# A change to a kernel

A Trainium2 kernel in raw Bass for eight cores. Each change is traced through the code before it is run; then its result is given, and at the end why.

## The inputs

From the reference program:

~~~python
D_MODEL = 1024
BATCH = 1
SEQ = 512
DEPTH = 1
N_META = 16
CHUNK = 64
PAD = CHUNK - N_META
M_HEADS = 4
R_HEADS = 4
HEAD_DIM = D_MODEL // (M_HEADS + R_HEADS)
M_WIDTH = M_HEADS * HEAD_DIM
R_WIDTH = R_HEADS * HEAD_DIM
MIX_WIDTH = M_WIDTH + R_WIDTH
PROJ_WIDTH = 4 * M_WIDTH + 4 * R_WIDTH + 2 * M_HEADS
PEER_HEADS = 8
PEER_KEYS = 128
PEER_EXPERTS = PEER_KEYS * PEER_KEYS
PEER_TOPK = 16
PEER_QDIM = 256
PEER_TOKEN_BLOCK = 256
ROPE_BASE = 10000.0
EPS = 1e-6
kernel_name = "hymba_mlstm_retnet_peer_block"
F32 = jnp.float32
_drawn_inputs = setup_inputs
def setup_inputs(seed: int = 0) -> dict:
    key = jax.random.key(seed)
    ks = jax.random.split(key, 16)
    nrm = jax.random.normal
    x = nrm(ks[0], (BATCH, SEQ, D_MODEL), F32)
    meta_tokens = nrm(ks[1], (N_META, D_MODEL), F32)
    norm1_w = 1.0 + 0.01 * nrm(ks[2], (DEPTH, D_MODEL), F32)
    w_in = nrm(ks[3], (DEPTH, D_MODEL, PROJ_WIDTH), F32) * D_MODEL ** -0.5
    i_bias = 0.1 * nrm(ks[4], (DEPTH, M_HEADS), F32)
    f_bias = jnp.linspace(3.0, 6.0, M_HEADS, dtype=F32)[None, :] + 0.01 * nrm(ks[5], (DEPTH, M_HEADS), F32)
    gate_bias = jnp.concatenate([i_bias, f_bias], axis=-1)
    m_norm_w = 1.0 + 0.01 * nrm(ks[6], (DEPTH, M_WIDTH), F32)
    r_norm_w = 1.0 + 0.01 * nrm(ks[7], (DEPTH, R_WIDTH), F32)
    w_out = nrm(ks[8], (DEPTH, MIX_WIDTH, D_MODEL), F32) * MIX_WIDTH ** -0.5
    norm2_w = 1.0 + 0.01 * nrm(ks[9], (DEPTH, D_MODEL), F32)
    peer_w_query = nrm(ks[10], (DEPTH, D_MODEL, PEER_HEADS * PEER_QDIM), F32) * D_MODEL ** -0.5
    peer_sub_keys = nrm(ks[11], (DEPTH, 2, PEER_KEYS, PEER_QDIM // 2), F32) * (PEER_QDIM // 2) ** -0.5
    peer_w_down = nrm(ks[12], (DEPTH, PEER_EXPERTS, D_MODEL), F32) * D_MODEL ** -0.5
    peer_w_up = nrm(ks[13], (DEPTH, PEER_EXPERTS, D_MODEL), F32) * PEER_HEADS ** -0.5
    final_norm_w = 1.0 + 0.01 * nrm(ks[14], (D_MODEL,), F32)
    return {"x": x, "meta_tokens": meta_tokens, "norm1_w": norm1_w, "w_in": w_in,
            "gate_bias": gate_bias, "m_norm_w": m_norm_w, "r_norm_w": r_norm_w, "w_out": w_out,
            "norm2_w": norm2_w, "peer_w_query": peer_w_query, "peer_sub_keys": peer_sub_keys,
            "peer_w_down": peer_w_down, "peer_w_up": peer_w_up, "final_norm_w": final_norm_w}
def setup_inputs(seed=0):
    import zlib
    import numpy as np
    out = dict(_drawn_inputs(seed))
    spreads = {}
    factors = {'m_norm_w': 23.843, 'r_norm_w': 41.726, 'norm2_w': 21.29, 'final_norm_w': 33.123}
    for name, (base, spread) in spreads.items():
        noise = np.random.default_rng([zlib.crc32(name.encode()), seed]).standard_normal(out[name].shape)
        drawn = base * np.exp(spread * noise) if base else spread * noise
        out[name] = __import__('jax').numpy.asarray(drawn.astype(out[name].dtype))
    for name, factor in factors.items():
        out[name] = (out[name] * factor).astype(out[name].dtype)
    return out
~~~

## The kernel

This version passes the check below. Parts that the changes do not touch are left out, as marked.

~~~python
import math
from contextlib import ExitStack
import concourse.bass as bass
from concourse import mybir
F32 = mybir.dt.float32
F32R = mybir.dt.float32r
F16 = mybir.dt.float16
BF16 = mybir.dt.bfloat16
U32 = mybir.dt.uint32
ALU = mybir.AluOpType
ACT = mybir.ActivationFunctionType
AX = mybir.AxisListType
CORES = 8
P = 128
D = 1024
KD = D // P
SEQ = 512
META = 16
PAD = 16
TOK = PAD + META + SEQ
NQ = SEQ // CORES
MH, RH = 4, 4
NH = MH + RH
HQ = MH * NQ
PH = 8
PAIRS = PH // 2
TOPK = 16
# ... lines 28 to 30 left out
SCALE = P ** -0.5
SMALL = 32
ROWS = [SMALL, P, P, P, P]
KT = len(ROWS)
T0 = [sum(ROWS[:t]) for t in range(KT)]
assert T0[-1] + ROWS[-1] == TOK
OWN = slice(TOK - NQ, TOK)
OWN0 = TOK - NQ - T0[-1]
# ... lines 39 to 46 stand in the diff
G_ROWS = 2 * F_ROW
G_FIRST = TOK // 2
RING = 8
B_Q = 0
B_KM = B_Q + KD + 1
B_KR_LAST = B_KM + MH
B_KR = [B_KM - 1] + list(range(B_KR_LAST, B_KR_LAST + RH - 1))
B_O = B_KR_LAST + RH - 1
B_V = B_O + KD
B_WO = B_V + NH
B_PQ = B_WO + NH
B_END = B_PQ + 4 * PAIRS
# ... lines 59 to 72 stand in the diff
def blocks_used(b):
    return b + 1 if b < B_KM else b if b < B_KR_LAST else b + 1 - RH
def ring_use(b):
    if b < B_V:
# ... lines 77 to 81 left out
def mixer_peer_kernel(nc, x_keys, x_own_in, w_blocks, w_gates, gate_bias, head_gain_in, gain1_in, gain2_in, final_gain,
                      keys_in, consts_in, gate_consts, rope_in, ret_in, w_experts, out):
    ctx = ExitStack()
    with ctx:
        def sb(name, shape, dt=F32, scope=ctx):
            return scope.enter_context(nc.sbuf_tensor(name, shape, dt))
        def sem(name):
            return ctx.enter_context(nc.semaphore(name))
        def share_place(name, *groups):
            made, most = [], 0
            for group in groups:
                with ExitStack() as region:
                    made += [sb(n, shape, dt, region) for n, shape, dt in group]
                most = max(most, sum(math.prod(shape[1:]) * (2 if dt in (F16, BF16) else 4) for n, shape, dt in group))
            sb(name, [P, -(-most // 4)])
            return made
        raw = sb("raw", [P, RING, D])
        ident = sb("ident", [P, P])
        one_row = sb("one_row", [1, P])
        consts = sb("consts", [P, C_END])
# ... lines 102 to 105 left out
        xt_h, xt_l, wv = share_place("xt_place", [("xt_h", [P, KD, TOK], F32R), ("xt_l", [P, KD, TOK], F32R)],
# ... lines 107 to 110 left out
        with ExitStack() as mixer_rows:
            xn_h = sb("xn_h", [P, KT, D], F32R, mixer_rows)
            xn_l = sb("xn_l", [P, KT, D], F32R, mixer_rows)
            with ExitStack() as region:
                xf = sb("xf", [P, KT, D], scope=region)
                gain_row = sb("gain_row", [1, D], scope=region)
                junk = sb("junk", [P, D], scope=region)
                wg = sb("wg", [P, KD, G_ROWS], scope=region)
                wg_split = sb("wg_split", [P, KD, 2, G_ROWS], F32R, region)
            with ExitStack() as region:
                krot = sb("krot", [P, 2, TOK], scope=region)
# ... lines 122 to 128 stand in the diff
                pm_l = sb("pm_l", [P, KT, HQ], F32R, region)
        with ExitStack() as region:
            rows = sb("rows", [P, GRING, 2, D], scope=region)
        pq_early = []
# ... lines 133 to 137 left out
        qp_h, qp_l, paT, gmask, diag, junk2, query_rows, qx, sc = share_place(
# ... lines 139 to 149 left out
        eidx = sb("eidx", [P, PAIRS, TOPK], U32)
        dist = sb("dist", [P, PAIRS, TOPK])
        expd = sb("expd", [P, PAIRS, TOPK])
        den = sb("den", [P, PAIRS, 2])
# ... lines 154 to 174 stand in the diff
        hstat = sb("hstat", [P, 2, 4, 2])
        rden = sb("rden", [P, 2])
        ps = ctx.enter_context(nc.psum_tensor("ps", [P, 8, 512], F32))
        x_loaded = [sem(f"x_loaded{t}") for t in range(KT)]
        w_loaded = [sem(f"w_loaded{u}") for u in range(RING)]
        gathered = [sem(f"gathered{s}") for s in range(GRING)]
        first_loaded, wg_loaded, const_loaded, rope_loaded, table_loaded = (
            sem(n) for n in ("first_loaded", "wg_loaded", "const_loaded", "rope_loaded", "table_loaded"))
        res_loaded, stored = sem("res_loaded"), sem("stored")
        ident_ready, gain_spread = sem("ident_ready"), sem("gain_spread")
        pq_loaded = [sem(f"pq_loaded{i}") for i in range(PAIRS)]
        q_rows_ready, q_tr = sem("q_rows_ready"), sem("q_tr")
        wv_loaded = [sem(f"wv_loaded{g}") for g in range(2)]
# ... lines 188 to 199 stand in the diff
        y_done = sem("y_done")
        query_read, q_turned, doubled, hg_doubled = (sem(n) for n in ("query_read", "q_turned", "doubled", "hg_doubled"))
        best_routed, qx_ready, sc_done, sc_ready, sc_used = (sem(n) for n in ("best_routed", "qx_ready", "sc_done", "sc_ready", "sc_used"))
        dist_ready, exp_ready, routed, dotted, gated, diag_ready, added = (
            sem(n) for n in ("dist_ready", "exp_ready", "routed", "dotted", "gated", "diag_ready", "added"))
        h_squared, h_summed, y_squared, y_summed, f_r, f_dve = (
            sem(n) for n in ("h_squared", "h_summed", "y_squared", "y_summed", "f_r", "f_dve"))
        block = ctx.enter_context(nc.Block())
        def per_head(ap):
            return ap.rearrange("p (h q) -> p h q", q=NQ)
# ... lines 210 to 215 left out
        def tile_cols(t):
            return slice(T0[t], T0[t] + ROWS[t])
# ... lines 218 to 223 left out
        def pair(j):
            return slice(j * P, (j + 1) * P)
        def token_half(n):
            return xt2[:, 2 * n:2 * n + 2, :, :].rearrange("p j a q -> p (j a q)"), ps[:, 1 + 2 * n, 0:2 * P]
        def turned_query(i, half):
            at = (2 + i % 2) * P
            return ps[:, 2 + half, at:at + P]
# ... lines 231 to 236 stand in the diff
        def _(sp):
            def load_block(b):
                n = ring_use(b)
                if n >= RING:
                    before = RINGED[n - RING]
                    if before in B_KR:
                        sp.wait_ge(k_lo, B_KR.index(before) + 1)
# ... lines 244 to 264 left out
            sp.dma_start(consts[:, :], consts_in).then_inc(const_loaded, 16)
            sp.dma_start(gconst[:, :], gate_consts).then_inc(const_loaded, 16)
            for b in range(B_KM, B_KR_LAST):
                load_block(b)
# ... lines 269 to 275 stand in the diff
            for b in range(B_O + 1, B_V):
                load_block(b)
            sp.wait_ge(k_done, RH)
            for h in range(NH):
                sp.dma_start(wv[:, h, :], w_blocks[B_V + h, :, :]).then_inc(wv_loaded[h // MH], 16)
            sp.dma_start(h_res[:, :], x_own_in).then_inc(res_loaded, 16)
            sp.dma_start(gain2[:, :], gain2_in).then_inc(res_loaded, 16)
            sp.dma_start(fgain[:, :], final_gain).then_inc(res_loaded, 16)
            for b in range(B_WO, B_PQ):
                load_block(b)
# ... lines 286 to 293 stand in the diff
            sp.wait_ge(pa_done, 2 * (KD // 2))
            load_queries(1)
            sp.wait_ge(w_used, blocks_used(B_WO - 1))
            load_queries(3)
            sp.wait_ge(f_dve, 1)
            sp.dma_start(out[:, 0:512], hg[0:NQ, 0:512]).then_inc(stored, 16)
            sp.wait_ge(stored, 32)
        @block.gpsimd
        def _(pool):
            def split_low(h):
                pool.wait_ge(k_hi, h + 1)
                nc.gpsimd.tensor_tensor(wk_l[:, h % 2, :], raw[:, ring_use(B_KR[h]) % RING, :], wk_h[:, h % 2, :].bitcast(F32),
                                        ALU.subtract).then_inc(k_lo, 1)
            nc.gpsimd.memset(one_row[:, :], 1.0).then_inc(ident_ready, 1)
            nc.gpsimd.memset(ident[:, :], 1.0).then_inc(ident_ready, 1)
            for n, way in enumerate((1, -1)):
                pool.wait_ge(ident_ready, n + 2)
                nc.gpsimd.affine_select(out=ident[:, :], in_=ident[:, :], compare_op=ALU.is_ge, fill=0.0, base=0,
# ... lines 312 to 323 stand in the diff
                i, k = divmod(n, TOPK)
                if n == 0:
                    pool.wait_ge(best_routed, 1)
                if n == 1 or (n and k % TOP8 == 0):
                    pool.wait_ge(routed, 2 * i + k // TOP8 + 1)
                if 2 * n == PQ_SLOT[1]:
                    pool.wait_ge(w_used, blocks_used(B_PQ + 7))
# ... lines 331 to 336 left out
        def _(act):
            own = [0]
            def link(ins):
                own[0] += 1
                ins.then_inc(act_step, 1)
                act.wait_ge(act_step, own[0])
# ... lines 343 to 356 left out
            def high_rows(n):
                t = NORM_OF[n]
                act.wait_ge(nt_xn, n + 1)
                if t == 0:
                    nc.scalar.copy(xn_h[SECOND_ROWS, t, :], xf[FIRST_ROWS, t, :])
                nc.scalar.copy(xn_h[0:ROWS[t], t, :], xf[0:ROWS[t], t, :]).then_inc(xn_hi, 1)
            def split_high(h):
                b = ring_use(B_KR[h])
                act.wait_ge(w_loaded[b % RING], 16 * (b // RING + 1))
                if h >= 2:
                    act.wait_ge(k_done, h - 1)
                nc.scalar.copy(wk_h[:, h % 2, :], raw[:, b % RING, :]).then_inc(k_hi, 1)
# ... lines 369 to 379 left out
            high_xt(2)
            token_rstd(4)
            high_xt(3)
# ... lines 383 to 415 stand in the diff
                nc.scalar.copy(*weighted_bank(g, b)).then_inc(pa_ready, 1)
            def head_rstd(g):
                act.wait_ge(mean_ready, g + 1)
                for j in range(2):
                    last = nc.scalar.activation(hsq[:, g, pair(j)], hx[:, g, pair(j)], ACT.Square, bias=hstat[:, g, 1, j:j + 1],
                                                accum_out=hstat[:, g, 2, j:j + 1])
                link(last)
                link(nc.scalar.activation(hstat[:, g, 2, :], hstat[:, g, 2, :], ACT.Ln, bias=EPS, scale=1.0 / P))
                nc.scalar.activation(hstat[:, g, 3, :], hstat[:, g, 2, :], ACT.Exp, scale=-0.5).then_inc(hr_ready, 1)
# ... lines 425 to 447 stand in the diff
                act.wait_ge(w_used, blocks_used(B_PQ + 4 * i + 3))
                nc.scalar.copy(query_rows[:, i % 2, :], ps[:, 4 + i % 2, 0:2 * P]).then_inc(query_read, 1)
                for half in range(2):
                    act.wait_ge(q_turned, 2 * i + half + 1)
                    nc.scalar.copy(qx[:, i % 2, half * P:(half + 1) * P], turned_query(i, half)).then_inc(qx_ready, 1)
# ... lines 453 to 501 left out
        def _(dve):
# ... lines 503 to 508 left out
            def link(ins):
                step(ins)
                behind()
# ... lines 512 to 533 left out
            low_xt(2)
            norm_rows(4)
            low_xt(3)
# ... lines 537 to 542 stand in the diff
            dve.wait_ge(const_loaded, 32)
            g_parts = ((slice(0, G_FIRST), 6), (slice(G_FIRST, TOK), 7))
            for dst, bank in g_parts:
                for gate, row in ((gf, F_ROW), (gi, 0)):
                    part = slice(row, row + MH)
                    last = nc.vector.tensor_scalar(gate[:, dst], ps[part, bank, 0:dst.stop - dst.start], gb[part, :], None, ALU.add)
            link(last)
            for dst, bank in g_parts:
                for gate, row in ((gf, F_ROW), (gi, 0)):
                    part = slice(G_ROWS + row, G_ROWS + row + MH)
                    last = nc.vector.tensor_tensor(gate[:, dst], gate[:, dst], ps[part, bank, 0:dst.stop - dst.start], ALU.add)
            link(last)
            nc.vector.scalar_tensor_tensor(gt, gf, -1.0, gf, ALU.mult, ALU.min).then_inc(g_an, 1)
            link(nc.vector.memset(one, 1.0))
            dve.wait_ge(g_ln, 1)
            link(nc.vector.scalar_tensor_tensor(gf, gf, 0.0, gt, ALU.min, ALU.subtract))
            link(nc.vector.tensor_tensor(gf, gf, live, ALU.mult))
            link(nc.vector.tensor_tensor_scan(gt, one, gf, 0.0, ALU.mult, ALU.add))
# ... lines 561 to 567 stand in the diff
                dve.wait_ge(qp_hi, b + 1)
                nc.vector.tensor_tensor(two_tiles(qp_l, b), ps[:, QP_BANK + b, :], two_tiles(qp_h, b).bitcast(F32), ALU.subtract).then_inc(qp_lo, 1)
            def turn_keys(h):
# ... lines 571 to 579 stand in the diff
                link(nc.vector.tensor_tensor(halves(krot[:, slot, :]), src, halves(rope[:, 0, :]), ALU.mult))
# ... lines 581 to 600 stand in the diff
            for src, dst in ((high, low), (low, high)):
                nc.vector.tensor_tensor(per_head(tmp[dst, 0, :]), per_head(qT[src, 1, :]),
                                        rope[src, 1, OWN].unsqueeze(1).broadcast_to([P // 2, RH, NQ]), ALU.mult)
# ... lines 604 to 621 stand in the diff
                    values = ps[:, V_BANK[g], pair(j)]
                    scale, by = (rden[:, j:j + 1], og[:, 0, pair(j)]) if g == 0 else (1.0, consts[:, C_ONE:C_ONE + P])
                    last = nc.vector.scalar_tensor_tensor(hx[:, g, pair(j)], values, scale, by, ALU.mult, ALU.mult, accum_out=hstat[:, g, 0, j:j + 1])
                link(last)
                nc.vector.tensor_scalar(hstat[:, g, 1, :], hstat[:, g, 0, :], -1.0 / P, None, ALU.mult).then_inc(mean_ready, 1)
                dve.wait_ge(mean_ready, g + 1)
                for j in range(2):
                    scale = head_gain[:, 0, pair(j)] if g == 0 else og[:, 1, pair(j)]
                    last = nc.vector.scalar_tensor_tensor(tmp[:, g, pair(j)], hx[:, g, pair(j)], hstat[:, g, 1, j:j + 1], scale, ALU.add, ALU.mult)
                step(last)
            def head_outputs(g):
                dve.wait_ge(hr_ready, g + 1)
# ... lines 634 to 660 stand in the diff
            head_outputs(1)
            dve.wait_ge(res_loaded, 48)
            dve.wait_ge(w_used, blocks_used(B_PQ - 1))
            for half in range(2):
                cols = slice(half * 2 * P, (half + 1) * 2 * P)
                nc.vector.tensor_tensor(h_gained[:, cols], ps[:, 0, cols], gain2[:, cols], ALU.mult).then_inc(hg_ready, 1)
# ... lines 667 to 752 left out
        def _(pe):
            def three(out_ap, stat, mov, first=True, last=True):
                for i, (s_, m_) in enumerate(((stat[0], mov[0]), (stat[0], mov[1]), (stat[1], mov[0]))):
                    ins = nc.tensor.matmul(out_ap, s_, m_, start=first and i == 0, stop=last and i == 2)
                return ins
            def block_of(b):
# ... lines 759 to 762 left out
                if b >= B_PQ:
                    i, part = divmod(b - B_PQ, 4)
# ... lines 765 to 768 left out
            def own_columns_times(b0, bank, ks):
                for k in ks:
                    w = block_of(b0 + k)
                    for half in range(2):
                        ins = nc.tensor.matmul(column_tile(bank, half), xq[:, k, :], w[:, half * 512:(half + 1) * 512], start=k == 0, stop=k == KD - 1)
                    ins.then_inc(w_used, 1)
# ... lines 775 to 803 left out
            pe.wait_ge(wg_lo, 1)
            pe.wait_ge(nt_lo, KT)
            for bank, cols in ((6, slice(0, G_FIRST)), (7, slice(G_FIRST, TOK))):
                for k in range(KD):
                    for n, part in enumerate((xt_h, xt_l)):
# ... lines 809 to 825 stand in the diff
            ins.then_inc(q_tr, 1)
            retention_keys(0)
# ... lines 828 to 887 stand in the diff
                        pe.wait_ge(*before[k])
                    w = slice(k * P, (k + 1) * P)
                    at = (k % 2) * HQ
                    out_ap = ps[:, PX_BANKS[g][k // 2], at:at + HQ]
                    nc.tensor.matmul(out_ap, xn_h[STACK, 0, w], p_h[STACK, 0, :], start=True, stop=False)
                    for t in range(1, KT):
                        ins = three(out_ap, (xn_h[:, t, w], xn_l[:, t, w]), (p_h[:, t, :], p_l[:, t, :]), False, t == KT - 1)
                    if k % 2 == 1:
                        ins.then_inc(pa_done, 1)
# ... lines 897 to 907 left out
            def turn_heads(g):
                pe.wait_ge(yn_ready, g + 1)
                for j in range(2):
                    ins = nc.tensor.transpose(ps[:, Y_BANK, g * HQ + j * P:g * HQ + (j + 1) * P], tmp[:, g, pair(j)], ident[:, :])
                ins.then_inc(y_tr, 1)
            def residual(bank):
                for half in range(2):
# ... lines 915 to 930 stand in the diff
            turn_heads(0)
            pe.wait_ge(res_loaded, 48)
            residual(0)
# ... lines 934 to 976 left out
            for half in range(2):
                part = slice(half * NQ, (half + 1) * NQ)
# ... lines 979 to 987 left out
            for n in range(PAIRS * TOPK):
                last = n == PAIRS * TOPK - 1
# ... lines 990 to 995 left out
            nc.tensor.matmul(ps[:, 7, 0:1], consts[:, C_MASK:C_MASK + 2 * NQ], sums[:, KT + 2:KT + 3], start=True, stop=True).then_inc(y_summed, 1)
def shape_constants(np):
    f32 = np.float32
    consts = np.zeros((P, C_END), f32)
    half = P // 2
    consts[:, C_ONE:C_ONE + P] = 1.0
# ... lines 1002 to 1013 stand in the diff
        front = PAD + NQ * (CORES - 1 - c)
        g = np.zeros((MH, TOK + MH * P), f32)
        g[:, front:TOK] = 1.0
        for h in range(MH):
            g[h, TOK + h * P:TOK + (h + 1) * P] = 1.0
        gate_consts.append(g)
        pos = (np.arange(TOK) - front).astype(f32)
        ang = np.tile((pos[None, :] * inv[:, None]).astype(f32).astype(np.float64), (2, 1))
# ... lines 1022 to 1028 stand in the diff
    import concourse.bacc as bacc
    from concourse.bass_utils import run_bass_kernel_spmd
    def columns(w):
        w = np.asarray(w)
# ... lines 1033 to 1040 left out
    part = [w_in0[:, n * MH * P:(n + 1) * MH * P] for n in range(8)]
# ... lines 1042 to 1047 left out
    consts, ret, gate_consts, rope = shape_constants(np)
# ... lines 1049 to 1079 left out
~~~

## The check

Each version is built for the chip and then run in the instruction-level simulator with its race detector on. The run must end, and the outputs must be finite and agree with the reference within bounds. A version can fail by a data race, a semaphore race, a deadlock, NaN or inf, wrong values, a read of memory that it has not written, or a refusal by the build. The simulator fills memory that was never written with NaN and refuses most reads of bytes that still belong to an earlier tile. The race detector takes semaphore waits and drains, with what follows from them, as order. Queue order serves between TensorE's matmuls and transposes, except in the row-tile case below; on another engine it does not order a compute instruction's write after an earlier compute instruction's read, whatever the distance. It also counts as data races, when nothing orders them, two engines on one PSUM bank and 32-partition quadrant, reads included; two matmuls from different row tiles of one tiling mode into one bank and quadrant; and two Pool instructions in which different Q7 cores both read or both write the same 16 partitions, the cores being counted from each operand's start partition. A wait on an engine's compute instruction covers its earlier compute instructions. Most reads of SBUF or PSUM bytes last written under another tensor's name are refused, padding included.

## Change 1, to the kernel above

~~~diff
--- before.py
+++ after.py
@@ -39,8 +39,12 @@
 FIRST_ROWS, SECOND_ROWS, THIRD_ROWS = (slice(n * SMALL, (n + 1) * SMALL) for n in range(3))
 STACK = slice(0, 3 * SMALL)
 BIG = slice(1, KT)
-S_AT = [(7, 0), (4, 0), (4, HQ), (5, 0), (5, HQ)]
-S_ORDER = [1, 2, 3, 4, 0]
+S_BANK = [4, 6]
+U_BANK = [0, 2]
+OWN_AT = 288
+R_BANK = [4, 0]
+TURN_BANK = 6
+TURN_SMALL = 4
 KHALF = TOK // 2
 NORM_OF = [KT - 1] + list(range(KT - 1))
 F_ROW = 32
@@ -59,14 +63,15 @@
 C_ONE = 0
 C_MASK = P
 C_IOTA = C_MASK + 2 * NQ
-C_END = C_IOTA + TOPK
+C_PAST = C_IOTA + TOPK
+C_END = C_PAST + NQ
 GRING = 9
 DRING = 4
 QP_BANK = 4
-PX_BANKS = [[0, 1, 2, 3], [4, 5, 7, 3]]
-O_BANK = 6
+PX_BANKS = [[2, 3, 0, 1], [5, 7, 6, 4]]
+O_BANK = 5
 V_BANK = [2, 1]
-Y_BANK = 6
+Y_BANK = 3
 PQ_SLOT = [14, 10]
 def gather_at(i, k):
     return i * TOPK + k
@@ -122,7 +127,7 @@
                 pr_h = sb("pr_h", [P, KT, HQ], F32R, region)
                 pr_l = sb("pr_l", [P, KT, HQ], F32R, region)
                 kshift = sb("kshift", [P, 2, TOK], scope=region)
-                prob = sb("prob", [P, KT, HQ], scope=region)
+                prob = sb("prob", [P, 2, TOK], scope=region)
                 with ExitStack() as inner:
                     g_rows = sb("g_rows", [MH, 4, TOK], scope=inner)
                 pm_h = sb("pm_h", [P, KT, HQ], F32R, region)
@@ -154,21 +159,21 @@
         dots = sb("dots", [P, PAIRS, TOPK])
         acts = sb("acts", [P, PAIRS, TOPK])
         gates = sb("gates", [P, PAIRS, TOPK])
-        gconst, ret, sc_rest, cand, cand_rest, eq, pick = share_place(
-            "ret_place", [("gconst", [MH, TOK + MH * P], F32)], [("ret", [P, KT, HQ], F32)],
+        gconst, sc_rest, cand, cand_rest, eq, pick = share_place(
+            "gconst_place", [("gconst", [MH, TOK + MH * P], F32)],
             [("sc_rest", [P, 2, NKEY], F32), ("cand", [P, TOPK, TOPK], F32), ("cand_rest", [P, TOPK * TOPK], F32),
              ("eq", [P, 2, 2 * TOP8, TOPK], F16), ("pick", [P, 2, 2 * TOP8, TOPK], F16)])
         rope, xt2, y = share_place("rope_place", [("rope", [P, 2, TOK], F32)], [("xt2", [P, KD // 2, 2, NQ], F32), ("y", [P, NH, NQ], F32)])
         xq = sb("xq", [P, KD, NQ])
-        ones_r = sb("ones_r", [P, P], F32R)
+        ret = sb("ret", [P, 2, TOK])
         gb = sb("gb", [G_ROWS, 1])
         own_rows = sb("own_rows", [MH, 2, NQ])
-        u_col = sb("u_col", [P, KT, MH])
+        own_col = sb("own_col", [P, 4])
         qT = sb("qT", [P, 2, HQ])
         qrot = sb("qrot", [P, HQ])
         tmp = sb("tmp", [P, 2, HQ])
-        floor_bc = sb("floor_bc", [P, HQ])
-        hden = sb("hden", [P, HQ])
+        hsum = sb("hsum", [P, 2])
+        hden = sb("hden", [P, 2])
         og = sb("og", [P, 2, HQ])
         hx = sb("hx", [P, 2, HQ])
         hsq = sb("hsq", [P, 2, HQ])
@@ -188,12 +193,12 @@
         w_used, k_hi, k_lo, k_done, k_turned = (sem(n) for n in ("w_used", "k_hi", "k_lo", "k_done", "k_turned"))
         act_step, dve_step = sem("act_step"), sem("dve_step")
         nt_r, nt_xn, nt_tr, nt_hi, nt_lo, own_xn, own_tr, xq_act, xq_dve, xn_hi, xn_split = (sem(n) for n in ("nt_r", "nt_xn", "nt_tr", "nt_hi", "nt_lo", "own_xn", "own_tr", "xq_act", "xq_dve", "xn_hi", "xn_split"))
-        wg_hi, wg_lo, g_mm, g_an, g_ln, g_u, g_fl, bc_done = (sem(n) for n in ("wg_hi", "wg_lo", "g_mm", "g_an", "g_ln", "g_u", "g_fl", "bc_done"))
-        ones_ready, d_pre, d_exp, d_mask, floor_ready = (sem(n) for n in ("ones_ready", "d_pre", "d_exp", "d_mask", "floor_ready"))
+        wg_hi, wg_lo, g_mm, g_an, g_ln, g_u = (sem(n) for n in ("wg_hi", "wg_lo", "g_mm", "g_an", "g_ln", "g_u"))
+        u_done, d_exp, floor_ready, qr_done, qr_ready = (sem(n) for n in ("u_done", "d_exp", "floor_ready", "qr_done", "qr_ready"))
         q_ready, qp_done, qp_hi, qp_lo, rot_ready = (sem(n) for n in ("q_ready", "qp_done", "qp_hi", "qp_lo", "rot_ready"))
-        s_done, p_ready, p_hi, p_lo, sr_done, pr_ready, pr_hi, pr_lo = (sem(n) for n in ("s_done", "p_ready", "p_hi", "p_lo", "sr_done", "pr_ready", "pr_hi", "pr_lo"))
-        den_done, den_read, den_ready, den_turned, pa_done, pa_ready = (
-            sem(n) for n in ("den_done", "den_read", "den_ready", "den_turned", "pa_done", "pa_ready"))
+        s_done, p_ready, p_turned, p_hi, p_lo, sr_done, pr_ready, pr_turned, pr_hi, pr_lo = (
+            sem(n) for n in ("s_done", "p_ready", "p_turned", "p_hi", "p_lo", "sr_done", "pr_ready", "pr_turned", "pr_hi", "pr_lo"))
+        pa_done, pa_ready = sem("pa_done"), sem("pa_ready")
         o_ready, mean_ready, hr_ready, yn_ready, y_tr, y_ready = (
             sem(n) for n in ("o_ready", "mean_ready", "hr_ready", "yn_ready", "y_tr", "y_ready"))
         hg_ready, h_ready, n2_tr, xt2_first, xt2_second = (sem(n) for n in ("hg_ready", "h_ready", "n2_tr", "xt2_first", "xt2_second"))
@@ -231,6 +236,13 @@
         def column_tile(bank, half):
             return ps[half * NQ:(half + 1) * NQ, bank, :]
         q_rows = hx[:, :, :].rearrange("p g n -> p (g n)")
+        query_part = [ap[:, :, :].rearrange("p g n -> p (g n)") for ap in (hx, tmp, hsq, og)]
+        def halves(ap):
+            return ap.rearrange("p (c n) -> p c n", c=2)
+        def both(bank):
+            return ps[:, bank:bank + 2, 0:KHALF]
+        turned_big = ps[:, TURN_BANK:TURN_BANK + 2, :].rearrange("p b (t n) -> p (b t) n", n=HQ)
+        turned_small = ps[FIRST_ROWS, TURN_SMALL, 0:HQ]
         def two_tiles(ap, b):
             return ap[:, 2 * b:2 * b + 2, :].rearrange("p k n -> p (k n)")
         @block.sync
@@ -269,7 +281,6 @@
             sp.dma_start(rope[:, :, :], rope_in).then_inc(rope_loaded, 16)
             for b in range(B_KR_LAST, B_O + 1):
                 load_block(b)
-            sp.wait_ge(bc_done, 1)
             sp.dma_start(ret[:, :, :], ret_in).then_inc(table_loaded, 16)
             sp.dma_start(head_gain[:, :, :], head_gain_in).then_inc(table_loaded, 16)
             sp.dma_start(keys_t[:, :, :], keys_in).then_inc(table_loaded, 16)
@@ -286,8 +297,7 @@
             def load_queries(i):
                 for n in range(4):
                     sp.dma_start(query_place(i)[:, n, :], w_blocks[B_PQ + 4 * i + n, :, :]).then_inc(pq_loaded[i], 16)
-            sp.wait_ge(den_done, 1)
-            sp.wait_ge(pr_lo, 2)
+            sp.wait_ge(pa_done, KD // 2)
             load_queries(0)
             sp.wait_ge(w_used, blocks_used(B_V + MH - 1))
             load_queries(2)
@@ -312,12 +322,6 @@
                                         pattern=[[way, P]], channel_multiplier=-way).then_inc(ident_ready, 1)
             split_low(0)
             split_low(1)
-            pool.wait_ge(const_loaded, 32)
-            nc.gpsimd.tensor_copy(ones_r[:, :], consts[:, C_ONE:C_ONE + P]).then_inc(ones_ready, 1)
-            pool.wait_ge(d_exp, 2)
-            last = prob[:, KT - 1, :]
-            nc.gpsimd.affine_select(out=per_head(last), in_=per_head(last), compare_op=ALU.is_ge, fill=0.0, base=OWN0,
-                                    pattern=[[0, MH], [1, NQ]], channel_multiplier=-1).then_inc(d_mask, 1)
             split_low(2)
             split_low(3)
             for n in range(PAIRS * TOPK):
@@ -383,33 +387,40 @@
             act.wait_ge(wg_loaded, 32)
             nc.scalar.copy(wg_split[:, :, 0, :], wg[:, :, :]).then_inc(wg_hi, 1)
             high_xt(4)
+            for n in range(3):
+                high_rows(n)
             act.wait_ge(w_used, KD)
             nc.scalar.copy(q_rows, ps[:, 4, :]).then_inc(q_rows_ready, 1)
             split_high(0)
-            high_rows(0)
+            high_rows(3)
+            high_rows(4)
             act.wait_ge(q_tr, 1)
             nc.scalar.copy(qT[:, :, :].rearrange("p g (h q) -> p h g q", q=NQ), ps[:, 5, :].rearrange("p (h g q) -> p h g q", g=2, q=NQ)).then_inc(q_ready, 1)
-            for n in range(1, KT):
-                high_rows(n)
+            split_high(1)
             act.wait_ge(g_an, 1)
             link(nc.scalar.activation(g_rows[:, 2, :], g_rows[:, 2, :], ACT.Exp))
             nc.scalar.activation(g_rows[:, 2, :], g_rows[:, 2, :], ACT.Ln, bias=1.0).then_inc(g_ln, 1)
-            split_high(1)
+            for b in range(4):
+                act.wait_ge(qr_done, b + 1)
+                nc.scalar.copy(query_part[b], ps[:, QP_BANK + b, :]).then_inc(qr_ready, 1)
             for b in range(4):
                 high_qp(b)
-            act.wait_ge(g_u, 1)
-            nc.scalar.activation(own_rows[:, 1, :], own_rows[:, 1, :], ACT.Exp, scale=-1.0).then_inc(g_fl, 1)
-            act.wait_ge(bc_done, 1)
-            nc.scalar.copy(floor_bc[:, :], ps[:, 6, HQ:2 * HQ]).then_inc(floor_ready, 1)
-            act.wait_ge(d_pre, 1)
-            nc.scalar.activation(prob[:, BIG, :], prob[:, BIG, :], ACT.Exp, scale=-1.0).then_inc(d_exp, 1)
-            nc.scalar.activation(prob[FIRST_ROWS, 0, :], prob[FIRST_ROWS, 0, :], ACT.Exp, scale=-1.0).then_inc(d_exp, 1)
-            def high_probs(dst, ready, done):
-                act.wait_ge(ready, 1)
-                nc.scalar.copy(dst[:, BIG, :], prob[:, BIG, :]).then_inc(done, 1)
-                act.wait_ge(ready, 2)
+            split_high(2)
+            def decay(j):
+                act.wait_ge(u_done, j + 1)
+                if j == 0:
+                    act.wait_ge(xn_split, KT)
+                nc.scalar.activation(halves(prob[:, j, :]), both(U_BANK[j]), ACT.Exp, bias=own_col[:, j:j + 1]).then_inc(d_exp, 1)
+            act.wait_ge(u_done, 1)
+            link(nc.scalar.copy(own_col[:, 0:2], ps[:, 1, OWN_AT:OWN_AT + 2]))
+            decay(0)
+            nc.scalar.activation(own_col[:, 2:4], ps[:, 1, OWN_AT + 2:OWN_AT + 4], ACT.Exp, scale=-1.0).then_inc(floor_ready, 1)
+            decay(1)
+            def high_probs(dst, turned, done):
+                act.wait_ge(turned, 1)
+                nc.scalar.copy(dst[:, BIG, :], turned_big).then_inc(done, 1)
                 for part in (THIRD_ROWS, FIRST_ROWS):
-                    ins = nc.scalar.copy(dst[part, 0, :], prob[FIRST_ROWS, 0, :])
+                    ins = nc.scalar.copy(dst[part, 0, :], turned_small)
                 ins.then_inc(done, 1)
             def read_weighted(g, b):
                 act.wait_ge(pa_done, 4 * g + b + 1)
@@ -425,23 +436,22 @@
             def read_heads(g):
                 act.wait_ge(y_tr, g + 1)
                 nc.scalar.copy(y[:, g * MH:(g + 1) * MH, :].rearrange("p h q -> p (h q)"), ps[:, Y_BANK, g * HQ:(g + 1) * HQ]).then_inc(y_ready, 1)
-            split_high(2)
-            high_probs(pm_h, p_ready, p_hi)
             split_high(3)
+            high_probs(pm_h, p_turned, p_hi)
             act.wait_ge(w_used, blocks_used(B_V - 1))
             nc.scalar.activation(og[:, :, :].rearrange("p g n -> p (g n)"), ps[:, O_BANK, :], ACT.Exp, scale=-1.0)
             nc.scalar.copy(tmp[:, 1, :], ps[:, O_BANK, HQ:2 * HQ]).then_inc(o_ready, 1)
-            high_probs(pr_h, pr_ready, pr_hi)
-            for b in range(KD // 2):
-                read_weighted(0, b)
-            act.wait_ge(den_done, 1)
-            nc.scalar.activation(hden[:, :], ps[:, 0, 0:HQ], ACT.Abs).then_inc(den_read, 1)
+            read_weighted(0, 0)
+            read_weighted(0, 1)
+            high_probs(pr_h, pr_turned, pr_hi)
+            read_weighted(0, 2)
+            read_weighted(0, 3)
             read_weighted(1, 0)
             head_rstd(0)
             read_weighted(1, 1)
-            read_heads(0)
             read_weighted(1, 2)
             read_weighted(1, 3)
+            read_heads(0)
             head_rstd(1)
             read_heads(1)
             def read_query(i):
@@ -537,6 +547,11 @@
             dve.wait_ge(wg_hi, 1)
             nc.vector.tensor_tensor(wg_split[:, :, 1, :], wg[:, :, :], wg_split[:, :, 0, :].bitcast(F32), ALU.subtract).then_inc(wg_lo, 1)
             low_xt(4)
+            for n, t in enumerate(NORM_OF):
+                r = ROWS[t]
+                dve.wait_ge(xn_hi, n + 1)
+                low_rows = xn_h[THIRD_ROWS, t, :] if t == 0 else xn_l[:, t, :]
+                nc.vector.tensor_tensor(low_rows, xf[0:r, t, :], xn_h[0:r, t, :].bitcast(F32), ALU.subtract).then_inc(xn_split, 1)
             gi, gf, gt, one = (g_rows[:, n, :] for n in range(4))
             live = gconst[:, 0:TOK]
             dve.wait_ge(g_mm, 1)
@@ -561,7 +576,7 @@
             link(nc.vector.tensor_tensor(gi, gi, gt, ALU.subtract))
             link(nc.vector.tensor_tensor(gi, gi, live, ALU.mult))
             link(nc.vector.tensor_tensor_scan(gf, one, gi, 0.0, ALU.mult, ALU.max))
-            nc.vector.tensor_copy(own_rows[:, 0, :], gf[:, OWN])
+            nc.vector.tensor_scalar(own_rows[:, 0, :], gf[:, OWN], -1.0, None, ALU.mult)
             nc.vector.tensor_tensor(own_rows[:, 1, :], gf[:, OWN], gt[:, OWN], ALU.add).then_inc(g_u, 1)
             low, high = slice(0, P // 2), slice(P // 2, P)
             def low_qp(b):
@@ -571,9 +586,7 @@
                 slot = h % 2
                 dve.wait_ge(k_done, h + 1)
                 if h >= 2:
-                    dve.wait_ge(sr_done, h - 1)
-                def halves(ap):
-                    return ap.rearrange("p (c n) -> p c n", c=2)
+                    dve.wait_ge(sr_done, 1)
                 src = ps[:, 2 * slot:2 * slot + 2, 0:KHALF]
                 for a, b in ((high, low), (low, high)):
                     nc.vector.tensor_tensor(halves(kshift[b, slot, :]), src[a], halves(rope[a, 1, :]), ALU.mult)
@@ -581,20 +594,6 @@
                 nc.vector.tensor_tensor(krot[:, slot, :], krot[:, slot, :], kshift[:, slot, :], ALU.add).then_inc(k_turned, 1)
             for b in range(4):
                 low_qp(b)
-            for n, t in enumerate(NORM_OF):
-                r = ROWS[t]
-                dve.wait_ge(xn_hi, n + 1)
-                low_rows = xn_h[THIRD_ROWS, t, :] if t == 0 else xn_l[:, t, :]
-                nc.vector.tensor_tensor(low_rows, xf[0:r, t, :], xn_h[0:r, t, :].bitcast(F32), ALU.subtract).then_inc(xn_split, 1)
-            dve.wait_ge(floor_ready, 1)
-            nc.vector.tensor_copy(u_col[FIRST_ROWS, 0, :], ps[FIRST_ROWS, 7, HQ:HQ + MH])
-            link(nc.vector.tensor_copy(u_col[:, BIG, :].rearrange("p t h -> p (t h)"), ps[:, 7, HQ + MH:HQ + KT * MH]))
-            dve.wait_ge(xn_split, KT)
-            for t in range(KT):
-                r = ROWS[t]
-                last = nc.vector.tensor_tensor(per_head(prob[0:r, t, :]), per_head(ps[0:r, 6, 0:HQ]),
-                                               u_col[0:r, t, :].unsqueeze(2).broadcast_to([r, MH, NQ]), ALU.subtract)
-            last.then_inc(d_pre, 1)
             dve.wait_ge(rope_loaded, 16)
             turn_keys(0)
             dve.wait_ge(q_ready, 1)
@@ -604,18 +603,21 @@
             link(nc.vector.tensor_tensor(per_head(qrot[:, :]), per_head(qT[:, 1, :]), rope[:, 0, OWN].unsqueeze(1).broadcast_to([P, RH, NQ]), ALU.mult))
             nc.vector.tensor_tensor(qrot[:, :], qrot[:, :], tmp[:, 0, :], ALU.add).then_inc(rot_ready, 1)
             turn_keys(1)
-            def weigh_scores(weights, ready):
-                for t in S_ORDER:
-                    bank, at = S_AT[t]
-                    r = ROWS[t]
-                    ins = nc.vector.scalar_tensor_tensor(prob[0:r, t, :], ps[0:r, bank, at:at + HQ], SCALE, weights[0:r, t, :], ALU.mult, ALU.mult)
-                    if t in (KT - 1, 0):
-                        ins.then_inc(ready, 1)
+            past = consts[:, C_PAST:C_PAST + NQ]
+            def weigh_memory(j):
+                dve.wait_ge(d_exp, j + 1)
+                link(nc.vector.tensor_tensor(prob[:, j, OWN], prob[:, j, OWN], past, ALU.mult))
+                dve.wait_ge(s_done, j + 1)
+                nc.vector.scalar_tensor_tensor(halves(prob[:, j, :]), both(S_BANK[j]), SCALE, halves(prob[:, j, :]), ALU.mult, ALU.mult,
+                                               accum_out=hsum[:, j:j + 1]).then_inc(p_ready, 1)
+            def weigh_retention(j):
+                dve.wait_ge(sr_done, j + 1)
+                nc.vector.scalar_tensor_tensor(halves(ret[:, j, :]), both(R_BANK[j]), SCALE, halves(ret[:, j, :]), ALU.mult, ALU.mult).then_inc(pr_ready, 1)
             def low_probs(dst_h, dst_l, done_h, done_l):
                 dve.wait_ge(done_h, 1)
-                nc.vector.tensor_tensor(dst_l[:, BIG, :], prob[:, BIG, :], dst_h[:, BIG, :].bitcast(F32), ALU.subtract).then_inc(done_l, 1)
+                nc.vector.tensor_tensor(dst_l[:, BIG, :], turned_big, dst_h[:, BIG, :].bitcast(F32), ALU.subtract).then_inc(done_l, 1)
                 dve.wait_ge(done_h, 2)
-                nc.vector.tensor_tensor(dst_h[SECOND_ROWS, 0, :], prob[FIRST_ROWS, 0, :], dst_h[FIRST_ROWS, 0, :].bitcast(F32), ALU.subtract).then_inc(done_l, 1)
+                nc.vector.tensor_tensor(dst_h[SECOND_ROWS, 0, :], turned_small, dst_h[FIRST_ROWS, 0, :].bitcast(F32), ALU.subtract).then_inc(done_l, 1)
             def head_sums(g):
                 dve.wait_ge(w_used, blocks_used(B_V + MH * (g + 1) - 1))
                 for j in range(2):
@@ -634,27 +636,25 @@
                 behind()
                 nc.vector.tensor_tensor(by_pair(tmp[:, g, :]), by_pair(tmp[:, g, :]), hstat[:, g, 3, :].unsqueeze(2).broadcast_to([P, 2, P]),
                                         ALU.mult).then_inc(yn_ready, 1)
-            dve.wait_ge(s_done, KT)
-            dve.wait_ge(d_exp, 2)
-            dve.wait_ge(d_mask, 1)
-            weigh_scores(prob, p_ready)
+            weigh_memory(0)
+            weigh_memory(1)
+            dve.wait_ge(table_loaded, 48)
+            weigh_retention(0)
+            turn_keys(2)
+            dve.wait_ge(floor_ready, 1)
+            dve.wait_ge(p_ready, 2)
+            link(nc.vector.scalar_tensor_tensor(hden[:, :], hsum[:, :], -1.0, hsum[:, :], ALU.mult, ALU.max))
+            link(nc.vector.tensor_tensor(hden[:, :], hden[:, :], own_col[:, 2:4], ALU.max))
+            link(nc.vector.reciprocal(rden[:, :], hden[:, :]))
             low_probs(pm_h, pm_l, p_hi, p_lo)
-            for h in range(2, RH):
-                turn_keys(h)
-            dve.wait_ge(table_loaded, 48)
-            dve.wait_ge(sr_done, RH)
-            dve.wait_ge(p_lo, 2)
-            weigh_scores(ret, pr_ready)
-            low_probs(pr_h, pr_l, pr_hi, pr_lo)
+            turn_keys(3)
+            weigh_retention(1)
             dve.wait_ge(o_ready, 1)
             link(nc.vector.tensor_scalar(og[:, :, :], og[:, :, :], 1.0, None, ALU.add))
             link(nc.vector.reciprocal(og[:, :, :], og[:, :, :]))
             link(nc.vector.tensor_tensor(og[:, 1, :], og[:, 1, :], tmp[:, 1, :], ALU.mult))
             link(nc.vector.tensor_tensor(og[:, 1, :], og[:, 1, :], head_gain[:, 1, :], ALU.mult))
-            dve.wait_ge(den_read, 1)
-            nc.vector.tensor_tensor(hden[:, :], hden[:, :], floor_bc[:, :], ALU.max).then_inc(den_ready, 1)
-            dve.wait_ge(den_turned, 1)
-            link(nc.vector.reciprocal(rden[:, :], ps[:, 0, HQ:HQ + 2]))
+            low_probs(pr_h, pr_l, pr_hi, pr_lo)
             head_sums(0)
             head_outputs(0)
             head_sums(1)
@@ -809,17 +809,19 @@
                         ins = nc.tensor.matmul(ps[0:2 * G_ROWS, bank, 0:cols.stop - cols.start], wg_split[:, k, :, :].rearrange("p a g -> p (a g)"),
                                                part[:, k, cols], start=k == n == 0, stop=k == KD - 1 and n == 1)
             ins.then_inc(g_mm, 1)
-            def retention_keys(h):
+            def retention_keys(h, cs=range(2)):
                 pe.wait_ge(k_lo, h + 1)
                 if h >= 2:
                     pe.wait_ge(k_turned, h - 1)
-                for c in range(2):
+                    pe.wait_ge(d_exp, h - 1)
+                for c in cs:
                     cols = slice(c * KHALF, (c + 1) * KHALF)
                     for k in range(KD):
                         w = slice(k * P, (k + 1) * P)
                         ins = three(ps[:, 2 * (h % 2) + c, 0:KHALF], (wk_h[:, h % 2, w], wk_l[:, h % 2, w]), (xt_h[:, k, cols], xt_l[:, k, cols]),
                                     k == 0, k == KD - 1)
-                ins.then_inc(k_done, 1)
+                if cs[-1] == 1:
+                    ins.then_inc(k_done, 1)
             pe.wait_ge(q_rows_ready, 1)
             for h in range(MH):
                 ins = nc.tensor.transpose(ps[:, 5, h * P:(h + 1) * P], q_rows[:, h * P:(h + 1) * P], ident[:, :])
@@ -828,60 +830,77 @@
             turned = [block_of(B_KM + h) for h in range(MH)]
             pe.wait_ge(q_ready, 1)
             pe.wait_ge(g_an, 1)
+            for j in range(2):
+                for half in range(2):
+                    for odd in range(2):
+                        h = 2 * j + odd
+                        ins = nc.tensor.matmul(column_tile(QP_BANK + 2 * j + half, odd), qT[:, 0, h * NQ:(h + 1) * NQ], turned[h][:, half * 512:(half + 1) * 512],
+                                               start=True, stop=True)
+                    ins.then_inc(qr_done, 1)
+            retention_keys(1, range(0, 1))
+            pe.wait_ge(qr_done, 4)
+            pe.sem_inc(w_used, MH)
+            pe.wait_ge(qr_ready, 4)
             for k in range(KD):
-                for h in range(MH):
-                    at = (k % 2) * HQ + h * NQ
-                    ins = nc.tensor.matmul(ps[:, QP_BANK + k // 2, at:at + NQ], turned[h][:, k * P:(k + 1) * P], qT[:, 0, h * NQ:(h + 1) * NQ],
-                                           start=True, stop=True)
+                for j in range(2):
+                    at = (k % 2) * HQ + j * P
+                    part, in_part = query_part[2 * j + k // 4], slice(k % 4 * P, (k % 4 + 1) * P)
+                    ins = nc.tensor.transpose(ps[:, QP_BANK + k // 2, at:at + P], part[:, in_part], ident[:, :])
                 if k % 2 == 1:
                     ins.then_inc(qp_done, 1)
-            pe.wait_ge(qp_done, KD // 2)
-            pe.sem_inc(w_used, MH)
-            retention_keys(1)
-            pe.wait_ge(g_u, 1)
+            retention_keys(1, range(1, 2))
+            def memory_scores(j):
+                for c in range(2):
+                    cols = slice(c * KHALF, (c + 1) * KHALF)
+                    for k in range(KD):
+                        ins = three(ps[:, S_BANK[j] + c, 0:KHALF], (qp_h[:, k, pair(j)], qp_l[:, k, pair(j)]), (xt_h[:, k, cols], xt_l[:, k, cols]),
+                                    k == 0, k == KD - 1)
+                ins.then_inc(s_done, 1)
+            def spread_gates(j):
+                pe.wait_ge(k_turned, j + 1)
+                if j == 0:
+                    pe.wait_ge(g_u, 1)
+                    for odd in range(2):
+                        part = slice(odd * NQ, (odd + 1) * NQ)
+                        for n in range(2):
+                            at = OWN_AT + 2 * n
+                            nc.tensor.matmul(ps[part, 1, at:at + 2], own_rows[:, n, :], ident[0:MH, odd:MH:2], start=True, stop=True)
+                at = TOK + 2 * j * P + NQ
+                for c in range(2):
+                    ins = nc.tensor.matmul(ps[:, U_BANK[j] + c, 0:KHALF], gconst[:, at:at + P], g_rows[:, 0, c * KHALF:(c + 1) * KHALF], start=True, stop=True)
+                ins.then_inc(u_done, 1)
+            def retention_scores(j):
+                if j == 0:
+                    pe.wait_ge(rot_ready, 1)
+                    pe.wait_ge(p_ready, 1)
+                else:
+                    pe.wait_ge(k_turned, RH)
+                for c in range(2):
+                    for odd in range(2):
+                        h = 2 * j + odd
+                        ins = nc.tensor.matmul(ps[odd * NQ:(odd + 1) * NQ, R_BANK[j] + c, 0:KHALF], qrot[:, h * NQ:(h + 1) * NQ],
+                                               krot[:, odd, c * KHALF:(c + 1) * KHALF], start=True, stop=True)
+                ins.then_inc(sr_done, 1)
+            def turn_probs(rows_of, turned_done):
+                for t in range(KT):
+                    for j in range(2):
+                        out_ap = turned_small[:, pair(j)] if t == 0 else turned_big[:, t - 1, pair(j)]
+                        ins = nc.tensor.transpose(out_ap, rows_of[:, j, tile_cols(t)], ident[:, :])
+                ins.then_inc(turned_done, 1)
             pe.wait_ge(const_loaded, 32)
             pe.wait_ge(qp_lo, 4)
-            for t in range(KT):
-                nc.tensor.transpose(ps[0:ROWS[t], 7, HQ + t * MH:HQ + (t + 1) * MH], g_rows[:, 0, tile_cols(t)], ident[0:MH, 0:MH])
-            pe.wait_ge(g_fl, 1)
-            for n in range(2):
-                for h in range(MH):
-                    at = n * HQ + h * NQ
-                    ins = nc.tensor.matmul(ps[:, 6, at:at + NQ], gconst[:, TOK + h * P:TOK + (h + 1) * P], own_rows[:, n, :], start=True, stop=True)
-            ins.then_inc(bc_done, 1)
-            for t in S_ORDER:
-                if t == 0:
-                    pe.wait_ge(d_pre, 1)
-                bank, at = S_AT[t]
-                cols = tile_cols(t)
-                for k in range(KD):
-                    ins = three(ps[0:ROWS[t], bank, at:at + HQ], (xt_h[:, k, cols], xt_l[:, k, cols]), (qp_h[:, k, :], qp_l[:, k, :]),
-                                k == 0, k == KD - 1)
-                ins.then_inc(s_done, 1)
-            def retention_scores(h):
-                pe.wait_ge(k_turned, h + 1)
-                if h == 0:
-                    pe.wait_ge(rot_ready, 1)
-                    pe.wait_ge(p_ready, 2)
-                for t in range(KT):
-                    bank, at = S_AT[t]
-                    ins = nc.tensor.matmul(ps[0:ROWS[t], bank, at + h * NQ:at + (h + 1) * NQ], krot[:, h % 2, tile_cols(t)],
-                                           qrot[:, h * NQ:(h + 1) * NQ], start=True, stop=True)
-                ins.then_inc(sr_done, 1)
+            memory_scores(0)
+            spread_gates(0)
+            memory_scores(1)
+            spread_gates(1)
+            retention_scores(0)
             retention_keys(2)
-            retention_scores(0)
+            retention_keys(3)
+            pe.wait_ge(p_ready, 2)
+            pe.wait_ge(pr_ready, 1)
+            turn_probs(prob, p_turned)
+            own_columns_times(B_O, O_BANK, range(KD))
             retention_scores(1)
-            retention_keys(3)
-            retention_scores(2)
-            own_columns_times(B_O, O_BANK, range(KD))
-            retention_scores(3)
-            def denominators():
-                high_low = slice(0, SECOND_ROWS.stop)
-                nc.tensor.matmul(ps[:, 0, 0:HQ], ones_r[high_low, :], pm_h[high_low, 0, :], start=True, stop=False)
-                for t in range(1, KT):
-                    for n, part in enumerate((pm_h, pm_l)):
-                        ins = nc.tensor.matmul(ps[:, 0, 0:HQ], ones_r[:, :], part[:, t, :], start=False, stop=t == KT - 1 and n == 1)
-                ins.then_inc(den_done, 1)
             def weighted_tokens(g, p_h, p_l, ks, before={}):
                 for k in ks:
                     if k in before:
@@ -915,16 +934,12 @@
                     nc.tensor.matmul(column_tile(bank, half), ident[:, half * NQ:(half + 1) * NQ], h_res[:, :], start=True, stop=False)
             pe.wait_ge(xn_split, KT)
             pe.wait_ge(p_lo, 2)
-            weighted_tokens(0, pm_h, pm_l, range(KD))
-            pe.wait_ge(ones_ready, 1)
-            pe.wait_ge(pa_ready, 1)
-            denominators()
+            weighted_tokens(0, pm_h, pm_l, range(KD // 2))
+            pe.wait_ge(pr_ready, 2)
+            turn_probs(ret, pr_turned)
+            weighted_tokens(0, pm_h, pm_l, range(KD // 2, KD))
             pe.wait_ge(pr_lo, 2)
             weighted_tokens(1, pr_h, pr_l, range(2))
-            pe.wait_ge(den_ready, 1)
-            for j in range(2):
-                ins = nc.tensor.matmul(ps[:, 0, HQ + j:HQ + j + 1], hden[0:1, pair(j)], consts[0:1, C_ONE:C_ONE + 1], start=True, stop=True)
-            ins.then_inc(den_turned, 1)
             pe.wait_ge(o_ready, 1)
             head_values(0)
             weighted_tokens(1, pr_h, pr_l, range(2, KD))
@@ -1002,12 +1017,12 @@
     for p in range(P):
         consts[p, C_MASK + p % NQ] = consts[p, C_MASK + NQ + p % NQ] = 1.0
     consts[:, C_IOTA:C_IOTA + TOPK] = np.arange(TOPK)
-    ret = np.zeros((P, KT, RH, NQ), f32)
-    for t in range(KT):
-        gap = np.arange(TOK - NQ, TOK)[None, :] - (T0[t] + np.arange(ROWS[t]))[:, None]
-        for h in range(RH):
-            lg = math.log1p(-2.0 ** (-5.0 - h))
-            ret[:ROWS[t], t, h] = np.where(gap >= 0, np.exp(lg * np.maximum(gap, 0)), 0.0)
+    consts[:, C_PAST:C_PAST + NQ] = np.arange(NQ)[None, :] <= np.arange(P)[:, None] % NQ
+    ret = np.zeros((2, NQ, RH // 2, TOK), f32)
+    gap = np.arange(TOK - NQ, TOK)[:, None] - np.arange(TOK)[None, :]
+    for h in range(RH):
+        lg = math.log1p(-2.0 ** (-5.0 - h))
+        ret[h % 2, :, h // 2] = np.where(gap >= 0, np.exp(lg * np.maximum(gap, 0)), 0.0)
     gate_consts, rope = [], []
     inv = (f32(10000.0) ** (-np.arange(half, dtype=f32) / f32(half))).astype(f32)
     for c in range(CORES):
@@ -1022,7 +1037,7 @@
         sin = np.sin(ang)
         sin[half:] *= -1.0
         rope.append(np.stack([np.cos(ang), sin], axis=1).astype(f32))
-    return consts, ret.reshape(P, KT, HQ), gate_consts, rope
+    return consts, ret.reshape(P, RH // 2, TOK), gate_consts, rope
 def kernel(x, meta_tokens, norm1_w, w_in, gate_bias, m_norm_w, r_norm_w, w_out, norm2_w,
            peer_w_query, peer_sub_keys, peer_w_down, peer_w_up, final_norm_w):
     import numpy as np
~~~

### Trace

1. Hunks in order.
- Constants: `S_BANK=[4,6]`, `U_BANK=[0,2]`, `OWN_AT=288`, `R_BANK=[4,0]`, turn banks 6, 7 and 4. `C_PAST` is added to consts, and the PX, O and Y banks move.
- Tensors: `prob` and `ret` become `[P,2,TOK]`. `ret` leaves the shared place, `own_col` and `hsum` are new, `hden` shrinks to `[P,2]`, and `ones_r`, `u_col` and `floor_bc` go.
- Semaphores: `u_done`, `qr_done`, `qr_ready`, `p_turned` and `pr_turned` come in. `bc_done`, `d_pre`, `d_mask` and the `den_*` set go.
- Views: `query_part` over hx, tmp, hsq and og; `both`; `turned_big`; `turned_small`.
- SP: the `ret` load loses `bc_done`, and `load_queries(0)` waits on `pa_done` 4. Pool: the mask and the `ones_r` copy go.
- ACT: row splits move earlier; query copies, `decay` and the floor exponential are added.
- DVE: row splits move earlier; `weigh_memory`, `weigh_retention` and the denominator are added.
- PE: queries are formed as rows and turned; scores have tokens on the free axis; probabilities are turned by PE.
- Host: the `past` mask and the new `ret` layout.

2. Query rows. The matmul writes `column_tile(QP_BANK + 2*j + half, odd)`. For j=0, half=0 heads 0 and 1 fill partitions 0-63 and 64-127 of bank 4. The last trip is j=1, half=1, bank 7. Bank 4 was read before `q_rows_ready` and bank 5 before `q_ready`. The gates of banks 6 and 7 were read by DVE before `g_an`. All three are waited on by PE. ACT copies bank 4+b after `qr_done` b+1, and PE waits `qr_ready` 4 before its transposes overwrite banks 4-7. For k=5, j=1 the source is `query_part[3]`, columns 128:256, and the target is bank 6 at 256+128, which is head order h*64+q. The layout holds.

3. Does DVE write `tmp` while PE still transposes from it? `low_qp(3)` waits `qp_hi` 4, which ACT raises after `qp_done` 4. That orders the rotation's write to `tmp`. The q rows in hx are overwritten only after ACT waited `q_tr`. Closed.

4. Split `retention_keys(1)`. The first call has `cs[-1]==0` and gives no increment; the second raises `k_done` to 2. Its `k_lo` 2 comes from `split_high(1)`, which now stands before ACT's `qr_done` waits. No cycle. The `sem_inc` of 4 on `w_used` follows `qr_done` 4, so the count is still 8+4=12.

5. Gate values. `ident[0:MH, odd:MH:2]` selects heads odd and odd+2, so column j of partition odd*64+q is head 2j+odd. `gconst` from `TOK + 2*j*P + NQ`, width 128, gives 64 columns of head 2j and 64 of 2j+1. The negated maximum is the bias, so `decay` computes exp(u-m). `past` is n <= p%64 on the OWN columns. `hsum` sums the scaled, weighted score, and `hden` is max(|sum|, exp(-(m+F))). The host `ret` reshape from (2,64,2,TOK) gives partition odd*64+q and middle index j. Values are right. KHALF is 272, so `OWN_AT` 288 to 291 lies clear of the spread in bank 1.

6. Moved row splits. DVE now reads xf before the gate chain, and the `link` waits of that chain cover those reads before krot is written. ACT waits `xn_split` 5 before writing prob. Closed by those two waits.

7. Who reads banks 0 and 1 after `spread_gates(0)`? ACT runs, in order, the copy of `ps[:, 1, OWN_AT:OWN_AT + 2]`, linked; `decay(0)`, reading `both(0)` and raising `d_exp` to 1; then `nc.scalar.activation(own_col[:, 2:4], ps[:, 1, OWN_AT + 2:OWN_AT + 4], ACT.Exp, scale=-1.0).then_inc(floor_ready, 1)`; then `decay(1)`, raising `d_exp` to 2. The floor read of bank 1 therefore stands after `d_exp` 1.

8. Which PE write comes next in bank 1? After `spread_gates(0)`: `memory_scores(1)` in banks 6, 7; `spread_gates(1)` in 2, 3; `retention_scores(0)` in 4, 5; `retention_keys(2)` in 0 and then 1. The last waits `k_lo` 3, `k_turned` 1 and `d_exp` h-1 = 1. Is the floor read ordered before it by any of them?
- `d_exp` 1 covers ACT only through `decay(0)`.
- `k_lo` 3 comes from Pool after `k_hi` 3, and `split_high(2)` stands before `decay(0)` on ACT.
- `k_turned` 2, waited in `spread_gates(1)`, is DVE's `turn_keys(1)`, ahead of any wait on `d_exp` or `floor_ready`.
- `rot_ready` is DVE's as well, earlier still than `turn_keys(1)`.
- `p_ready` 1 is `weigh_memory(0)`, which waits `d_exp` 1 and `s_done` 1 only. The `d_exp` 2 wait belongs to `weigh_memory(1)`, giving `p_ready` 2, which PE awaits only after `retention_keys(3)`.
- `floor_ready` is waited only by DVE, after `turn_keys(2)`, which itself needs `k_done` 3 from this very write.
No path remains. Columns 290-291 and 0-271 are disjoint, but the Trainium skill's PSUM page states that two engines on one bank and quadrant collide whatever the columns. Both accesses cover all four quadrants of bank 1, and the check counts an unordered pair as a race.

9. Does `retention_keys(3)` suffer the same? It waits `d_exp` 2, which follows the floor read, and it writes banks 2 and 3, so it is ordered.

10. Remaining banks. `turn_probs(prob)` writes 6, 7 and 4 after `p_ready` 2 and `pr_ready` 1. `retention_scores(1)` writes 0 and 1 after `k_turned` 4. `turn_probs(ret)` follows `p_lo` 2 and `pr_ready` 2. The first weighted banks 2 and 3 were read by `turn_keys(3)`, covered by `k_turned` 4; banks 0 and 1 follow `pr_ready` 2. These are closed.

11. Progress. DVE reaches `turn_keys(2)` after `weigh_retention(0)`, which needs `table_loaded` 48 and `sr_done` 1. `retention_keys(3)` needs `k_lo` 4 from `split_high(3)`, which comes after `decay(1)` with `u_done` 2 already given. No cycle is found, and the arithmetic is sound. The one fault is the bank 1 pair of step 8. In time the tiny floor read probably finishes long before, but ordering by waits is what the detector counts, so a data race is the forecast.

Verdict before the run: it fails with a data race (chance of passing: 13 in 100).

### Result

The version failed with a data race.

~~~text
PsumBankConflict: PSUM bank conflict (core 0): PE WRITE(ps) and the earlier Activation READ(ps) both use PSUM bank 1, partitions 0-31, and nothing orders them: the earlier instruction is Activation instruction #46 and engine PE is only synchronized with Activation instructions through #45.
Prior Instruction I-525 : ACT Activation out=[dt.float32@own_col_set+2:[[4, 128], [1, 2]]] in=[dt.float32@ps_set+802:[[4096, 128], [1, 2]], 0, -1, 0] func=ActivationFunctionType.Exp  update:S[floor_ready]++1
Current Instruction I-1917 :  PE Matmult out=[dt.float32@ps_set+512:[[4096, 128], [1, 272]]] in=[dt.float32r@xt_h_set+272:[[4352, 128], [1, 272]], dt.float32r@wk_h_set:[[2048, 128], [1, 128]]] start_tensor_calc=True stop_tensor_calc=False tile_size=(128, 128) tile_position=(0, 0) 
~~~

## Trying a fix

Step 8 found it: Activation #46 (I-525) is the floor read of bank 1 raising `floor_ready`, while PE, through `d_exp` 1, knows only #45, `decay(0)`. I-1917 writes that bank in `retention_keys(2)`. Issuing the read before `decay(0)` lets the existing wait cover it.

~~~diff
--- before.py
+++ after.py
@@ -414,6 +414,6 @@
             act.wait_ge(u_done, 1)
             link(nc.scalar.copy(own_col[:, 0:2], ps[:, 1, OWN_AT:OWN_AT + 2]))
+            nc.scalar.activation(own_col[:, 2:4], ps[:, 1, OWN_AT + 2:OWN_AT + 4], ACT.Exp, scale=-1.0).then_inc(floor_ready, 1)
             decay(0)
-            nc.scalar.activation(own_col[:, 2:4], ps[:, 1, OWN_AT + 2:OWN_AT + 4], ACT.Exp, scale=-1.0).then_inc(floor_ready, 1)
             decay(1)
             def high_probs(dst, turned, done):
~~~

The floor read needs only `u_done` 1, already waited on. Once it precedes `decay(0)`, the wait for `d_exp` 1 in `retention_keys(2)` covers every Activation read of bank 1. No count changes, no wait is added and no increment moves behind a wait, so no deadlock can arise. `own_col` columns 0:2 and 2:4 stay separate. The remaining risk is a later fault that this one hid, most likely around places whose lines are left out. Chance of passing: 82 in 100.

The patched version passed the check.

The run confirms that raising `d_exp` after the floor read closes the bank 1 race in the simulator; the version was not run on a chip. The patch cures it by order. It gives up `decay(0)`, and what waits on `d_exp` 1, being free of the floor read. "covers every Activation read of bank 1" is too wide: by `PX_BANKS`, `read_weighted(0, 3)` likely reads it later. A wait of PE for `floor_ready` 1 before `retention_keys(2)` would order the pair too (not run).

## Why change 1 failed

The deciding rule is in the Trainium skill's PSUM page and in the check: two engines on one bank and quadrant collide at any address. A wait on an engine's compute instruction covers its earlier compute instructions and nothing issued after it.

Before the change the floor copy read bank 6 and raised `floor_ready`. DVE waited on that before `d_pre`, and PE waited on `d_pre` before it wrote bank 6 again.

By the PSUM page a real overlap on a chip raises `PSUM_COLLISION` and can return wrong data. Nothing in the failing version forbids the overlap, but PE runs `memory_scores(1)` and more in between, so one is improbable in time (not run).

The trace in hindsight. Steps 7 and 8 decided it, and both hold. Step 9, that `d_exp` 2 covers the later key block, agrees with the code. Step 10 holds on the printed waits for the banks it names. It does not trace the second weighted group's banks or `head_values`, whose body is left out. The pass of the patched version settles, for the simulator, the doubts closed in steps 2 to 6, 10 and 11. No second fault showed.

To carry over. When PE writes a PSUM bank and quadrant that ACT has read several times, check that a wait of PE leads back, directly or through another engine, to the last of those reads or to an ACT compute instruction or explicit drain issued after it, even where the columns are disjoint.
